# A change to a kernel

A Trainium2 kernel in raw Bass. Each change is traced through the code before it is run; then its result is given, and at the end why.

## The inputs

From the reference program:

~~~python
D_MODEL = 2048
BATCH = 1
SEQ = 256
DEPTH = 2
N_MIXERS = 4
EPS = 1e-6
SSM_D_INNER = 2 * D_MODEL
SSM_HEAD_DIM = 64
SSM_N_HEADS = SSM_D_INNER // SSM_HEAD_DIM
SSM_N_GROUPS = 8
SSM_HEADS_PER_GROUP = SSM_N_HEADS // SSM_N_GROUPS
SSM_D_STATE = 128
SSM_CONV = 4
SSM_CHUNK = 128
SSM_CONV_DIM = SSM_D_INNER + 2 * SSM_N_GROUPS * SSM_D_STATE
SSM_IN_DIM = SSM_D_INNER + SSM_CONV_DIM + SSM_N_HEADS
NSA_N_HEADS = 16
NSA_HEAD_DIM = D_MODEL // NSA_N_HEADS
NSA_KV_GROUPS = 4
NSA_HEADS_PER_GROUP = NSA_N_HEADS // NSA_KV_GROUPS
NSA_KV_DIM = NSA_KV_GROUPS * NSA_HEAD_DIM
NSA_CMP_STRIDE = 16
NSA_CMP_BLOCK = 2 * NSA_CMP_STRIDE
NSA_CMP_HIDDEN = 256
NSA_SEL_BLOCK = 64
NSA_TOP_N = 16
NSA_WINDOW = 512
NSA_Q_BLOCK = 32
NSA_IN_DIM = NSA_N_HEADS * NSA_HEAD_DIM + 6 * NSA_KV_DIM + 3 * NSA_N_HEADS
NSA_FORCE = 1e4
GDN_QK_HEADS = 16
GDN_V_HEADS = 32
GDN_HEAD_DIM = 128
GDN_KEY_DIM = GDN_QK_HEADS * GDN_HEAD_DIM
GDN_VAL_DIM = GDN_V_HEADS * GDN_HEAD_DIM
GDN_CONV = 4
~~~

The reference program's inputs, by name, type and shape:

~~~text
x: float32 [1, 256, 2048]
mix_norm: float32 [2, 2048]
ffn_norm: float32 [2, 2048]
ssm_w_in: float32 [1, 2048, 10304]
ssm_conv_w: float32 [1, 4, 6144]
ssm_conv_b: float32 [1, 6144]
ssm_dt_bias: float32 [1, 64]
ssm_a_log: float32 [1, 64]
ssm_d: float32 [1, 64]
ssm_norm: float32 [1, 4096]
ssm_w_out: float32 [1, 4096, 2048]
nsa_w_in: float32 [1, 2048, 5168]
nsa_q_norm: float32 [1, 128]
nsa_k_norm: float32 [1, 128]
nsa_cmp_pos: float32 [1, 32, 128]
nsa_cmp_k_w1: float32 [1, 4096, 256]
nsa_cmp_k_w2: float32 [1, 256, 128]
nsa_cmp_v_w1: float32 [1, 4096, 256]
nsa_cmp_v_w2: float32 [1, 256, 128]
nsa_w_out: float32 [1, 2048, 2048]
gdn_w_in: float32 [0, 2048, 12352]
gdn_conv_w: float32 [0, 4, 8192]
gdn_a_log: float32 [0, 32]
gdn_dt_bias: float32 [0, 32]
gdn_norm: float32 [0, 128]
gdn_w_out: float32 [0, 4096, 2048]
sgu_w_in: float32 [0, 2048, 8192]
sgu_norm: float32 [0, 4096]
sgu_w_s: float32 [0, 16, 128, 128]
sgu_b_s: float32 [0, 16, 128]
sgu_w_out: float32 [0, 4096, 2048]
ffn_w_gu: float32 [2, 2048, 11264]
ffn_conv_w: float32 [2, 3, 5632]
ffn_conv_b: float32 [2, 5632]
ffn_w_down: float32 [2, 5632, 2048]
~~~

## The kernel

This version passes the check below. Parts that the changes do not touch are left out, as marked.

~~~python
from contextlib import ExitStack
import numpy as np
import concourse.bass as bass
from concourse import mybir
P = 128
T = 256
L = 128
D_TILES = 2048 // P
RING = 4
UNIT = 8
WARM = 12
EPS = 1e-6
GROUPS = 8
GH = 8
HD = 64
XT_G = 4
HEADS = GROUPS * GH
S_TILES = XT_G * GROUPS
FFN_TILES = 5632 // P
KVG = 4
HPG = 4
NCMP = T // 16 - 1
CMP_L = 32
# ... lines 24 to 26 left out
SET_TILES = (0, 8, 4, 12)
SET_BANKS = ((3, 4), (0, 1), (3, 4), (2, 5))
TURN_BANKS = (2, 5, 0, 1)
FOLD_BANK = 6
NEG = -1e30
FLOOR = -1e20
ROWS = 32
# ... lines 34 to 42 left out
CONST = {}
# ... lines 44 to 52 left out
    def __init__(self, before, blocks, tiles, dram, first_tile=0, per_body=2, banks=None, together=1, first_banks=None):
        self.unit0 = before.unit0 + before.units if before else -PLAIN_UNITS
        self.tile0 = before.tile0 + before.tiles if before else 0
        self.blocks, self.tiles, self.dram, self.first = blocks, tiles, dram, first_tile
# ... lines 57 to 73 left out
class Woven(Phase):
# ... lines 75 to 77 left out
        self.order, at = [], 0
# ... lines 79 to 89 left out
    def source(self, v):
# ... lines 91 to 95 left out
        m, at = 9 + SET_TILES[k // 4], (k % 4 * 2 + c) * 2 * P
        return self.dram[m:m + 4, :, at:at + 2 * P].rearrange("m p n -> p m n")
def trunk(nc, x_in, consts_in, head_in, w_ssm_in, w_ssm_out, w_gu0, w_gu1, w_down0, w_down1, w_nsa_in,
# ... lines 99 to 115 left out
    with ctx:
        def sb(name, shape, dt=F32, on=None):
            return (on or ctx).enter_context(nc.sbuf_tensor(name, shape, dt))
        def sem(name):
            return ctx.enter_context(nc.semaphore(name))
# ... lines 121 to 126 left out
        ones = sb("ones", [P, P])
        ident = sb("ident", [P, P])
# ... lines 129 to 131 left out
        rstd = sb("rstd", [P, T])
# ... lines 133 to 136 left out
        with ExitStack() as st:
            with ExitStack() as st2:
                xsq = sb("xsq", [P, D_TILES, T], F32, st2)
                xg = [sb(f"xg{c}", [P, 4, T], F32, st2) for c in range(4)]
                xy = [sb(f"xy{c}", [P, 4, T], F32, st2) for c in range(4)]
                w0 = sb("w0", [P, 2, UNIT * P], F32, st2)
                wdt = sb("wdt", [P, D_TILES, HEADS], F32, st2)
                xss = sb("xss", [P, T], F32, st2)
                dt_two = sb("dt_two", [P, T], F32, st2)
                dt_odd = sb("dt_odd", [HEADS, T], F32, st2)
            y_ssm = sb("y_ssm", [P, S_TILES, 2 * T], F32R, st)
            xf = sb("xf", [P, XT_G, T], F32, st)
            bc = sb("bc", [P, 2, T], F32, st)
            sz = sb("sz", [P, XT_G, T], F32, st)
            xdt = sb("xdt", [P, 2, XT_G * P], F32, st)
            xw = sb("xw", [P, XT_G * P], F32, st)
            sbt = sb("sbt", [P, 3 * L], F32, st)
            wcum = sb("wcum", [P, GH, 2, L], F32, st)
            cex = sb("cex", [P, GH, L], F32, st)
            yz = sb("yz", [P, XT_G, T], F32, st)
            grs = sb("grs", [P, T], F32, st)
            xpad = sb("xpad", [P, 3 + T], F32, st)
            cv = sb("cv", [P, T], F32, st)
            tk = sb("tk", [P, 5, HEADS], F32, st)
            hc = sb("hc", [HEADS, 2], F32, st)
        with ExitStack() as st:
            hid = sb("hid", [P, FFN_TILES, 2 * T], F32R, st)
            gpad = sb("gpad", [P, 2 + T], F32, st)
            gcv = sb("gcv", [P, T], F32, st)
            gact = sb("gact", [P, T], F32, st)
            up = sb("up", [P, T], F32, st)
        with ExitStack() as st:
            with ExitStack() as st2:
                cin = [sb(f"cin{i}", [P, CMP_L * CMP_N], F32R, st2) for i in range(2)]
# ... lines 171 to 180 left out
            vcs = sb("vcs", [ROWS + NCMP, P], F32, st)
# ... lines 182 to 205 left out
            v_st = kv[:, 6:8].rearrange("p a t -> p (a t)")
        pick = ident[:].rearrange("p (h r) -> p h r", r=ROWS)[:, :, 0]
        def q_std_t(G):
            return ps[1 if is_body(G, KVG - 1) else 2][:, 480:480 + 2 * HPG]
        ps = [ctx.enter_context(nc.psum_tensor(f"ps{i}", [P, 2 * T], F32)) for i in range(4)]
        po = ctx.enter_context(nc.psum_tensor("po", [P, 2, 2 * T], F32))
        ps += [po[:, 0], po[:, 1]]
        pq = ctx.enter_context(nc.psum_tensor("pq", [P, 2, 2 * T], F32))
        ps += [pq[:, 0], pq[:, 1]]
        def out_banks(G, h):
            return pq[:, :, 0:L] if is_body(G, KVG - 1) and h == HPG - 1 else po[:, :, h % 2 * L:(h % 2 + 1) * L]
        def bank(p, i, k):
            if p.first_banks and isinstance(i, int) and i == 0:
                return ps[p.first_banks[k]]
            return ps[p.banks[k % len(p.banks)]]
        cum_dram = nc.dram_tensor("cum_scratch", (HEADS, T), F32, kind="Internal").ap()
        raw_landed = [sem(f"raw_landed{i}") for i in range(RING)]
        unit_rounded = sem("unit_rounded")
        unit_split = sem("unit_split")
        unit_used = sem("unit_used")
# ... lines 226 to 241 left out
        dt_done, dt_copied, dt_moved, dt_formed = sem("dt_done"), sem("dt_copied"), sem("dt_moved"), sem("dt_formed")
        dt_abs, dt_exp, dt_step = sem("dt_abs"), sem("dt_exp"), sem("dt_step")
        a_exp, cum_ready, ncum_ready = sem("a_exp"), sem("cum_ready"), sem("ncum_ready")
        wend_ready, cum_stored, tk_formed, tk_ready = sem("wend_ready"), sem("cum_stored"), sem("tk_formed"), sem("tk_ready")
# ... lines 246 to 271 left out
        o_done, pt1_ready, o_rounded, o_ready = sem("o_done"), sem("pt1_ready"), sem("o_rounded"), sem("o_ready")
# ... lines 273 to 291 left out
        def norm_weight(n, m):
            at = CONST["ffn_norm" if n % 2 else "mix_norm"] + n // 2 * D_TILES
            return cst[:, bass.ds(m + at, 1)]
        def is_body(i, n):
            return isinstance(i, int) and i == n
# ... lines 297 to 305 left out
        def _(sp):
# ... lines 307 to 328 left out
            sp.dma_start(wdt[:], w_ssm_in[0].rearrange("p (k c) -> p k c", c=P)[:, :, 0:HEADS]).then_inc(wdt_landed, 16)
# ... lines 330 to 338 left out
        def _(act):
# ... lines 340 to 342 left out
            def round_unit(c, n, i=0, step=0):
# ... lines 344 to 349 left out
                act.activation(w_hi[:, slot, 0:n * P], raw[:, slot, 0:n * P], ACT.Copy).then_inc(unit_rounded, 1)
            def take_cross(p, i, k, n=T):
# ... lines 352 to 356 left out
                act.activation(cross[:, (p.tile0 + k) % 2, 0:n], bank(p, i, k)[:, n:2 * n], ACT.Copy).then_inc(cross_copied, 1)
            def stream_std(n):
# ... lines 359 to 363 left out
                act.activation(rstd[:], total, ACT.Sqrt, scale=1.0 / (times * D_TILES * P), bias=eps[:, 0:1]).then_inc(std_ready, 1)
            for c, (m0, m1) in enumerate(X_PIECES):
# ... lines 366 to 369 left out
            act.dma_start(hc[:], head_in).then_inc(consts_landed, 16)
            def first_high(k):
                act.wait_ge(xy_ready, k + 1)
                act.activation(xn[:, 4 * k:4 * k + 4, 0:T], xy[k][:], ACT.Copy).then_inc(xn_rounded, 1)
# ... lines 374 to 376 left out
            round_unit(1, unit_sizes[1])
            first_high(2)
            first_high(3)
            act.wait_ge(consts_landed, 32)
            def dt_part(v):
                if v == 0:
                    act.wait_ge(dt_done, 1)
                    act.activation(dt_two[:], ps[4][:, 0:T], ACT.Copy).then_inc(dt_copied, 1)
                    act.wait_ge(dt_copied, 1)
                    act.dma_start(dt_odd[:], dt_two[HEADS:2 * HEADS]).then_inc(dt_moved, 16)
                    act.activation(hc[:, 1:2], hc[:, 1:2], ACT.Exp).then_inc(a_exp, 1)
                elif v == 2:
                    act.wait_ge(dt_formed, 1)
                    act.activation(wcum[0:HEADS, 1], wcum[0:HEADS, 0], ACT.Abs).then_inc(dt_abs, 1)
                    act.wait_ge(dt_abs, 1)
                    act.activation(wcum[0:HEADS, 1], wcum[0:HEADS, 1], ACT.Exp, scale=-1.0).then_inc(dt_exp, 1)
                elif v == 11:
                    act.wait_ge(cum_ready, 2)
                    act.activation(wcum[0:HEADS, 6], wcum[0:HEADS, 5], ACT.Copy, scale=-1.0).then_inc(ncum_ready, 1)
                    act.activation(wcum[0:HEADS, 7, 0], wcum[0:HEADS, 5, 0], ACT.Exp, scale=-1.0,
                                   bias=wcum[0:HEADS, 5, 0, L - 1:L]).then_inc(wend_ready, 1)
                elif v == 15:
                    act.wait_ge(tk_formed, 1)
                    act.activation(tk[:], ps[3][:, 0:5 * HEADS].rearrange("p (a h) -> p a h", a=5), ACT.Copy).then_inc(tk_ready, 1)
            def conv_first(p, g, k, c):
                n = 6 * g + c
                act.wait_ge(tile_out, p.tile0 + k + 1 + g * p.per_body)
                act.wait_ge(conv_act, n)
                act.activation(cv[:], xpad[:, 3:3 + T], ACT.Identity, scale=cst[:, bass.ds(n * 4 + (CONST["ssm_conv_w"] + 3), 1)],
# ... lines 406 to 416 left out
            def scan_sbt(g):
                act.wait_ge(turned, g + 1)
                act.activation(sbt[:], ps[4][:, 0:3 * L], ACT.Copy).then_inc(sbt_ready, 1)
            def scan_ecum(g):
                act.wait_ge(cum_landed, 32 * (g + 1))
                act.activation(cex[:], cex[:], ACT.Exp).then_inc(ecum_ready, 1)
# ... lines 423 to 432 left out
            def scan_std(g):
                act.wait_ge(gss_done, g + 1)
                act.activation(grs[:], ps[4][:, 0:T], ACT.Sqrt, scale=1.0 / (XT_G * P), bias=eps[:, 0:1]).then_inc(gstd_ready, 1)
            def scan_round(g):
                act.wait_ge(yn_ready, g + 1)
                act.activation(y_ssm[:, bass.ds(g * XT_G, XT_G), 0:T], yz[:], ACT.Copy).then_inc(y_rounded, 1)
# ... lines 439 to 474 left out
            def weighted(n, m, p):
                act.wait_ge(tile_out, p.tile0 + 1 + m)
                act.activation(xn[:, bass.ds(m, 1), 0:T], resid[:, bass.ds(m, 1)], ACT.Copy, scale=norm_weight(n, m)).then_inc(xn_rounded, 1)
# ... lines 478 to 493 left out
            def ffn(l, p_gu, p_down):
                def body(j, nxt):
                    jj = j + l * FFN_TILES
                    gate_at = 2 if is_body(j, 0) else 1
                    for v in range(4):
# ... lines 499 to 503 left out
                        if v == gate_at + 1:
                            act.wait_ge(tile_out, p_gu.tile0 + 1 + 2 * j)
                            act.wait_ge(gate_act, jj)
                            act.activation(gcv[:], gpad[:, 2:2 + T], ACT.Identity,
                                           scale=cst[:, bass.ds(j * 3 + (CONST["ffn_conv_w"] + 3 * l * FFN_TILES + 2), 1)],
# ... lines 509 to 513 left out
                        if v == 3:
                            take_cross(p_gu, j, 1)
                            act.wait_ge(h_formed, jj + 1)
                            act.activation(hid[:, bass.ds(j, 1), 0:T], up[:].rearrange("p (o t) -> p o t", o=1), ACT.Copy).then_inc(hid_rounded, 1)
# ... lines 518 to 534 left out
            act.activation(gate[:], gate[:], ACT.Exp, scale=-1.0).then_inc(gexp_ready, 1)
            def cin_round(i):
                act.wait_ge(cin_formed, i + 1)
                act.activation(cin[i][:, 0:CMP_L * CMP_N].rearrange("p (l n) -> p l n", l=CMP_L)[:, :, 0:KVG * NCMP],
                               cin_f[i].rearrange("p l g n -> p l (g n)"), ACT.Copy).then_inc(cin_rounded, 1)
# ... lines 540 to 546 left out
            def key_std():
                act.wait_ge(ksq_ready, 2)
                act.activation(krs[:], krs[:], ACT.Sqrt, scale=1.0 / P, bias=eps[:, 0:1]).then_inc(kstd_ready, 1)
            def keys_out():
                act.wait_ge(kqn_ready, 1)
                for n in range(2):
                    for t in range(2):
                        act.wait_ge(k_turned, 2 * n + t + 1)
                        act.activation(keys[n][:, :, t * L:(t + 1) * L], ps[TURN_BANKS[2 * n + t]][:].rearrange("p (g k) -> p g k", g=KVG),
                                       ACT.Copy, scale=kqn[:]).then_inc(k_ready, 1)
            def cmp_copy(i):
                act.wait_ge(unit_used, p.unit0 + p.inner_at[8 * i + 7] + 1)
                act.wait_ge(cin_ready, 2)
                act.activation(halves[i], ps[7][0:CMP_N, 0:T], ACT.Copy).then_inc(cmp_copied, 1)
# ... lines 561 to 658 left out
        def _(pe):
            def gemm_unit(p, i, v, x, n=T):
                k, cut = p.plan(i)[v]
# ... lines 662 to 673 left out
            def blocks(acc, x, kbs, slot, n_blocks, n=T, quarters=False, b0=0, last=True):
                for b, kb in enumerate(kbs, b0):
# ... lines 676 to 679 left out
                    mm = pe.matmul(acc[:, 0:2 * n], w_hi[:, slot, cols], x[:, kb, 0:2 * n], start=False, stop=(kb == n_blocks - 1),
                                   skip_group_check=True)
                if last:
                    mm.then_inc(unit_used, 1)
            def cmp_unit(p, v, u):
# ... lines 685 to 690 left out
                for b in range(4):
# ... lines 692 to 695 left out
                    mm = pe.matmul(acc, rows, lo, start=False, stop=(l == CMP_L - 1))
                mm.then_inc(unit_used, 1)
            def cmp_fold(i):
# ... lines 699 to 701 left out
                for f in range(2):
                    mm = pe.matmul(ps[FOLD_BANK][:, f * KVG * NCMP:(f + 1) * KVG * NCMP], halves[i][:, f * P:(f + 1) * P],
                                   fold[0:CMP_N], start=True, stop=True)
                mm.then_inc(cmp_folded, 1)
            def stream_norm(n):
# ... lines 707 to 710 left out
                pe.matmul(ps[2][:, 0:T], ones[:], ssq[:], start=True, stop=True).then_inc(ssum_done, 1)
# ... lines 712 to 731 left out
            for c, (m0, m1) in enumerate(X_PIECES):
                pe.wait_ge(xsq_ready, c + 1)
                for m in range(m0, m1):
                    mm = pe.matmul(ps[2][m % 4 * ROWS:(m % 4 + 1) * ROWS, 0:T], ones[:, 0:ROWS], xsq[:, m], start=(m < 4), stop=(m >= D_TILES - 4))
                if c < 3:
                    constants(3)
            mm.then_inc(xss_summed, 1)
            def plain_block(kb):
                pe.wait_ge(w0_landed[kb // UNIT], 16)
                pe.wait_ge(xg_ready, kb // 4 + 1)
                return pe.matmul(bank(ph["ssm"], 0, 0)[:, 0:T], w0[:, kb // UNIT, kb % UNIT * P:(kb % UNIT + 1) * P], xg[kb // 4][:, kb % 4],
# ... lines 743 to 745 left out
            pe.matmul(ps[2][:, T:2 * T], ones[:], xss[:], start=True, stop=True).then_inc(ssum_done, 1)
            for kb in range(1, D_TILES):
                mm = plain_block(kb)
            mm.then_inc(tile0_done, 1)
            pe.wait_ge(wdt_landed, 16)
            for kb in range(D_TILES):
                mm = pe.matmul(ps[4][kb % 2 * HEADS:(kb % 2 + 1) * HEADS, 0:T], wdt[:, kb], xg[kb // 4][:, kb % 4],
                               start=(kb < 2), stop=(kb >= D_TILES - 2))
            mm.then_inc(dt_done, 1)
            constants(1)
            p = ph["ssm"]
            for c in range(2):
                pe.wait_ge(unit_split, c + 1)
                blocks(bank(p, 0, 1), xn, range(8 * c, 8 * c + 8), c, p.blocks, quarters=True)
            pe.wait_ge(ident_set, 1)
            def turn_dt():
                pe.wait_ge(ncum_ready, 1)
                pe.wait_ge(wend_ready, 1)
                for a, src in enumerate((wcum[0:HEADS, 4, 0], wcum[0:HEADS, 4, 1], wcum[0:HEADS, 6, 0], wcum[0:HEADS, 6, 1],
                                         wcum[0:HEADS, 7, 0])):
                    mm = pe.transpose(ps[3][:, a * HEADS:(a + 1) * HEADS], src, ident[0:HEADS, 0:HEADS])
                mm.then_inc(tk_formed, 1)
            def scan_turn(g):
                pe.wait_ge(conv_act, 6 * g + 6)
                pe.wait_ge(tk_ready, 1)
                pe.wait_ge(xdt_ready, g)
                pe.wait_ge(gstd_ready, g)
                pe.wait_ge(yz_step, 2 * g)
                for c in range(2):
                    cut = slice(c * L, (c + 1) * L)
                    for t in range(XT_G):
                        pe.transpose(ps[2 + c][:, t * P:(t + 1) * P], xf[:, t, cut], ident[:])
                pe.matmul(ps[4][:, 0:2 * L], bc[:, 0, 0:L], bc[:, 1], start=True, stop=True)
                pe.matmul(ps[4][:, 2 * L:3 * L], bc[:, 0, L:T], bc[:, 1, L:T], start=True, stop=True).then_inc(turned, 1)
            def scan_y(g):
# ... lines 781 to 783 left out
                for h in range(GH):
                    y = ps[2 + h // 4][HD * (h % 2):HD * (h % 2 + 1), (h // 2 % 2) * T:(h // 2 % 2 + 1) * T]
                    xh = slice(h * HD, (h + 1) * HD)
                    pe.matmul(y[:, 0:L], xdt[:, 0, xh], wcum[:, h, 0], start=True, stop=True)
                    pe.matmul(y[:, L:T], xdt[:, 1, xh], wcum[:, h, 1], start=True, stop=False)
                    mm = pe.matmul(y[:, L:T], xw[:, xh], cex[:, h], start=False, stop=True)
                mm.then_inc(y_done, 1)
            def scan_sumsq(g):
                pe.wait_ge(sq_summed, g + 1)
                pe.matmul(ps[4][:, 0:T], ones[:], xdt[:, 0, 0:T], start=True, stop=True).then_inc(gss_done, 1)
# ... lines 794 to 837 left out
            def set_unit(p, v, k, c):
# ... lines 839 to 845 left out
                for b in range(2):
                    kb = 2 * u + b
                    hi, lo = (w[:, slot].rearrange("p (m k n) -> p m k n", m=4, k=2)[:, :, b] for w in (w_hi, w_lo))
                    for t, acc in enumerate(accs):
# ... lines 850 to 852 left out
                        mm = pe.matmul(acc, x_lo, hi, start=False, stop=(kb == D_TILES - 1), skip_group_check=True)
                mm.then_inc(unit_used, 1)
            def turn_keys():
                pe.wait_ge(kt_ready, 1)
                for n in range(2):
                    for t in range(2):
                        for g in range(KVG):
                            mm = pe.transpose(ps[TURN_BANKS[2 * n + t]][:, g * L:(g + 1) * L], kt[n][:, (t * KVG + g) * P:(t * KVG + g + 1) * P],
                                              ident[:])
                        mm.then_inc(k_turned, 1)
# ... lines 863 to 872 left out
            def compressed():
                pe.wait_ge(w2_landed, 16)
                pe.wait_ge(chid_ready, 2)
                for m in range(2):
                    mm = pe.matmul(ps[6][:, 0:KVG * NCMP], w2[:, m], chid[:, m], start=(m == 0), stop=(m == 1))
                mm.then_inc(kcmp_done, 1)
                for g in range(KVG):
                    for m in range(2):
                        mm = pe.matmul(ps[7][0:NCMP, g * P:(g + 1) * P], chid[:, 2 + m, g * NCMP:(g + 1) * NCMP], w2[:, 2 + m],
                                       start=(m == 0), stop=(m == 1))
                mm.then_inc(vcmp_done, 1)
            def turn_gates():
                pe.wait_ge(gexp_ready, 1)
                pe.wait_ge(vcmp_out, 1)
                for c in range(2):
                    mm = pe.transpose(ps[7][:, c * 48:(c + 1) * 48], gate[0:48, c * L:(c + 1) * L], ident[0:48, 0:48])
                mm.then_inc(gt_done, 1)
            kvf, kcf = kv[:].rearrange("p a t -> p (a t)"), kc[:].rearrange("p g n -> p (g n)")
            def query_sums(G):
# ... lines 892 to 894 left out
                for h in range(HPG):
                    mm = pe.matmul(ps[6][h * ROWS:(h + 1) * ROWS, 0:T], ones[:, 0:ROWS], qsq[:, h], start=True, stop=True)
                mm.then_inc(qss_done, 1)
            def turn_query_roots(G):
# ... lines 899 to 901 left out
                for c in range(2):
                    mm = pe.matmul(q_std_t(G)[:, c * HPG:(c + 1) * HPG], psq[:, c * L:(c + 1) * L], pick, start=True, stop=True)
                mm.then_inc(qstd_turned, 1)
            def scores(G, h):
# ... lines 906 to 913 left out
                mm = pe.matmul(ps[3][:, L:3 * L], q_st[:, h, L:T], kvf[:, bass.ds((G + 16) * T, T)], start=True, stop=True)
                mm.then_inc(scores_done, 1)
            def turn_probs(G, h):
# ... lines 917 to 920 left out
                for b in range(2):
                    for a in range(3):
                        mm = pe.transpose(ps[6 + b][:, a * L:(a + 1) * L], prs[u][:, b, a * L:(a + 1) * L], ident[:])
                    if b == 0:
                        pe.transpose(ps[6][0:ROWS + NCMP, 3 * L:4 * L], prc[:, u].rearrange("p c n -> p (c n)")[:, 0:ROWS + NCMP], ident[:])
                mm.then_inc(turned_p, 1)
            def outputs(G, h):
                o, pth = out_banks(G, h), pts[h % 2]
                pe.wait_ge(staged, G + 1)
                pe.wait_ge(pt0_ready, G * HPG + (h + 1))
                pe.wait_ge(pt1_ready, G * HPG + (h + 1))
                if not isinstance(G, int) or 1 <= G * HPG + h < D_TILES - 1:
                    pe.wait_ge(o_ready, G * HPG + h)
                for b in range(2):
                    for c, a, cut in ((0, 0, slice(0, L)), (1, 0, slice(L, T)), (1, 1, slice(T, 3 * L))):
                        pe.matmul(o[:, c], v_st[:, (2 * b + a) * P:(2 * b + a + 1) * P], pth[:, b, cut], start=(a + b == 0), stop=False)
                for c in range(2):
                    at = slice(c * ROWS, c * ROWS + NCMP)
                    mm = pe.matmul(o[:, c], vcs[at], pth[at, 0, 3 * L:4 * L], start=False, stop=True)
                mm.then_inc(o_done, 1)
            def before(G, v):
                if v == 0:
                    outputs(G, 2)
                if v == 1:
                    pe.wait_ge(qstd_ready, G + 2)
                    turn_probs(G, 3)
                if v == 3:
                    outputs(G, 3)
# ... lines 949 to 957 left out
            def q_body(g):
                if is_body(g, 1):
                    pe.wait_ge(k_ready, 5)
                for v in range(ph["q"].body):
# ... lines 962 to 975 left out
                    elif v == 3:
                        pe.wait_ge(ksq_ready, 3)
                        pe.matmul(ps[6][:, P:P + KVG * NCMP], ones[:], kcsq, start=True, stop=True).then_inc(kss_done, 1)
# ... lines 979 to 1025 left out
        def _(dve):
            TT, TS, STT = dve.tensor_tensor, dve.tensor_scalar, dve.scalar_tensor_tensor
            def split_unit(c, n, i=0, step=0):
# ... lines 1029 to 1032 left out
                TT(w_lo[:, slot, 0:n * P], raw[:, slot, 0:n * P], w_hi[:, slot, 0:n * P].bitcast(F32), ALU.subtract).then_inc(unit_split, 1)
            def tile_sum(p, i, k, dst, n=T):
                dve.wait_ge(cross_copied, crosses(p) + k + 1 + i * p.per_body)
                summed = TT(dst, bank(p, i, k)[:, 0:n], cross[:, (p.tile0 + k) % 2, 0:n], ALU.add)
                if p.tile0 in SCALED:
                    summed.then_inc(raw_sum, 1)
                    dve.wait_ge(raw_sum, SCALED[p.tile0] + k + 1 + i * p.per_body)
                    TT(dst, dst, rstd[:] if len(dst.shape) == 2 else rstd[:].unsqueeze(1), ALU.mult).then_inc(tile_out, 1)
                else:
                    summed.then_inc(tile_out, 1)
            def stream_rstd(n):
# ... lines 1044 to 1046 left out
                dve.reciprocal(rstd[:], rstd[:]).then_inc(rstd_ready, 1)
# ... lines 1048 to 1051 left out
            def scaled(k):
                TT(xy[k][:], xg[k][:], rstd[:].unsqueeze(1).broadcast_to([P, 4, T]), ALU.mult).then_inc(xy_ready, 1)
            def rest(k):
                dve.wait_ge(xn_rounded, k + 1)
                TT(xn[:, 4 * k:4 * k + 4, T:2 * T], xy[k][:], xn[:, 4 * k:4 * k + 4, 0:T].bitcast(F32), ALU.subtract).then_inc(xn_ready, 1)
            dve.wait_ge(gains_landed, 16)
            for c, (m0, m1) in enumerate(X_PIECES):
                dve.wait_ge(x_landed[c], 16)
                for m in range(m0, m1):
                    last = TS(xg[m // 4][:, m % 4], resid[:, m], col("mix_norm", m), None, ALU.mult)
# ... lines 1062 to 1071 left out
            rest(1)
            scaled(2)
            scaled(3)
            rest(2)
            split_unit(1, unit_sizes[1])
            rest(3)
            dve.wait_ge(consts_landed, 32)
            def dt_in():
                dve.wait_ge(dt_copied, 1)
                dve.wait_ge(dt_moved, 16)
                link(TT(h[7], dt_two[0:HEADS], dt_odd[:], ALU.add))
                link(TT(h[7], h[7], rstd[0:HEADS], ALU.mult))
                TS(h[0], h[7], hc[:, 0:1], None, ALU.add).then_inc(dt_formed, 1)
                dve.wait_ge(dt_formed, 1)
                TS(h[4], h[0], 0.0, None, ALU.max)
            step = [0]
            h = [wcum[0:HEADS, k].rearrange("p c l -> p (c l)") for k in range(GH)]
            def link(ins):
                step[0] += 1
                ins.then_inc(dt_step, 1)
                dve.wait_ge(dt_step, step[0])
            def dt_part(v):
                if v == 0:
                    dve.wait_ge(dt_exp, 1)
                    link(TS(h[2], h[1], 2.0, None, ALU.add))
                    link(dve.reciprocal(h[2], h[2]))
                if v == 1:
                    link(TT(h[2], h[2], h[1], ALU.mult))
                    link(TT(h[3], h[2], h[2], ALU.mult))
                    link(TS(h[1], h[3], 1.0 / 19, None, ALU.mult))
                if 2 <= v <= 5:
                    for k in (12 - 2 * v, 11 - 2 * v):
                        link(STT(h[1], h[1], 1.0 / (2 * k + 1), h[3], ALU.add, ALU.mult))
                if v == 6:
                    link(STT(h[1], h[1], 1.0, h[2], ALU.add, ALU.mult))
                    link(STT(h[4], h[1], 2.0, h[4], ALU.mult, ALU.add))
                if v == 7:
                    dve.wait_ge(a_exp, 1)
                    link(TS(h[6], h[4], hc[:, 1:2], -1.0, ALU.mult, ALU.mult))
                    for c in range(2):
                        dve.tensor_tensor_scan(wcum[0:HEADS, 5, c], ones[0:HEADS, 0:L], wcum[0:HEADS, 6, c], 0.0,
                                               ALU.mult, ALU.add).then_inc(cum_ready, 1)
            def conv_pad(p, g, k):
                if is_body(g, 0) and k == 0:
                    dve.wait_ge(tile0_done, 1)
                    TT(xpad[:, 3:3 + T], bank(p, g, k)[:, 0:T], rstd[:], ALU.mult).then_inc(tile_out, 1)
                    return
                dve.wait_ge(conv_tap, 3 * (6 * g + k))
                tile_sum(p, g, k, xpad[:, 3:3 + T])
            def conv_tap_of(g, k, j):
                n = 6 * g + k
# ... lines 1123 to 1126 left out
                STT(cv[:], xpad[:, j:j + T], cst[:, bass.ds(n * 4 + (CONST["ssm_conv_w"] + j), 1)], cv[:], ALU.mult, ALU.add).then_inc(conv_tap, 1)
            def per_head(a, g):
                return tk[:, a, bass.ds(g * GH, GH)].unsqueeze(2).broadcast_to([P, GH, HD])
            def scan_xdt(g):
# ... lines 1131 to 1133 left out
                for c in range(2):
                    last = TT(xdt[:, c].rearrange("p (h d) -> p h d", h=GH), ps[2 + c][:].rearrange("p (h d) -> p h d", h=GH), per_head(c, g), ALU.mult)
                last.then_inc(xdt_ready, 1)
                dve.wait_ge(xdt_ready, g + 1)
                TT(xw[:].rearrange("p (h d) -> p h d", h=GH), xdt[:, 0].rearrange("p (h d) -> p h d", h=GH), per_head(4, g), ALU.mult).then_inc(xw_ready, 1)
# ... lines 1139 to 1144 left out
            def scan_yz(g):
# ... lines 1146 to 1153 left out
                TT(yz[:], yz[:], sz[:], ALU.mult).then_inc(yz_step, 1)
# ... lines 1155 to 1161 left out
            def scan_rest(g):
                dve.wait_ge(y_rounded, g + 1)
                TT(y_ssm[:, bass.ds(g * XT_G, XT_G), T:2 * T], yz[:], y_ssm[:, bass.ds(g * XT_G, XT_G), 0:T].bitcast(F32), ALU.subtract).then_inc(y_ready, 1)
# ... lines 1165 to 1199 left out
            def last_scan_urgent(v):
                if v == 3:
                    scan_w(GROUPS - 1)
                if v == 7:
                    dve.wait_ge(ysq_ready, GROUPS)
                    TT(xdt[:, 0], xdt[:, 0], xdt[:, 1], ALU.add).then_inc(sq_half, 1)
                    dve.wait_ge(sq_half, GROUPS)
                    TT(xdt[:, 0, 0:T], xdt[:, 0, 0:T], xdt[:, 0, T:2 * T], ALU.add).then_inc(sq_summed, 1)
            def weighted_rest(n, m):
                flat = lambda a: a.rearrange("p o t -> p (o t)")
                dve.wait_ge(xn_rounded, XN_READY[n] - D_TILES + 1 + m)
                STT(flat(xn[:, bass.ds(m, 1), T:2 * T]), flat(resid[:, bass.ds(m, 1)]), norm_weight(n, m),
                    flat(xn[:, bass.ds(m, 1), 0:T]).bitcast(F32), ALU.mult, ALU.subtract).then_inc(xn_ready, 1)
            def out_tiles(p, n):
                def body(i, nxt):
                    for v in range(p.body):
# ... lines 1216 to 1225 left out
                        if v in p.ends(i):
# ... lines 1227 to 1230 left out
                            if p is ph["down1"]:
                                dve.wait_ge(unit_used, p.unit0 + v + 1 + i * p.body)
                                TT(row, row, bank(p, i, k)[:, T:2 * T], ALU.add).then_inc(resid_step, 1)
                                dve.wait_ge(resid_step, RESID[p.tile0] + k + 1 + i * p.per_body)
                                TT(row, bank(p, i, k)[:, 0:T], row, ALU.add).then_inc(tile_out, 1)
                                continue
                            dve.wait_ge(cross_copied, crosses(p) + k + 1 + i * p.per_body)
                            TT(row, row, cross[:, t], ALU.add).then_inc(resid_step, 1)
                            dve.wait_ge(resid_step, RESID[p.tile0] + k + 1 + i * p.per_body)
                            TT(row, bank(p, i, k)[:, 0:T], row, ALU.add).then_inc(tile_out, 1)
# ... lines 1241 to 1244 left out
            def ffn(l, p_gu, p_down):
                dve.memset(gpad[:, 0:2], 0.0).then_inc(gpad_set, 1)
                dve.wait_ge(gpad_set, l + 1)
                def body(j, nxt):
                    jj = j + l * FFN_TILES
                    gate_at = 2 if is_body(j, 0) else 1
                    for v in range(4):
# ... lines 1252 to 1257 left out
                        if v == gate_at + 1:
                            dve.wait_ge(gconv_begun, jj + 1)
                            for a in (1, 0):
                                STT(gcv[:], gpad[:, a:a + T], cst[:, bass.ds(j * 3 + (CONST["ffn_conv_w"] + 3 * l * FFN_TILES + a), 1)],
                                    gcv[:], ALU.mult, ALU.add).then_inc(gtap, 1)
                                if a:
                                    dve.wait_ge(gtap, jj * 2 + 1)
                        if v == 3:
# ... lines 1266 to 1269 left out
                            TT(up[:], up[:], gact[:], ALU.mult).then_inc(h_formed, 1)
                            dve.wait_ge(hid_rounded, jj + 1)
                            row = hid[:, bass.ds(j, 1)].rearrange("p o t -> p (o t)")
                            TT(row[:, T:2 * T], up[:], row[:, 0:T].bitcast(F32), ALU.subtract).then_inc(hid_ready, 1)
# ... lines 1274 to 1330 left out
            def mask(G, h):
# ... lines 1332 to 1337 left out
                TT(prc[:, u, :, 0:NCMP], ps[2][:, 0:2 * (NCMP + L)].rearrange("p (c n) -> p c n", c=2)[:, :, 0:NCMP], mskc[:], ALU.add).then_inc(cmp_masked, 1)
                for b in range(2):
                    for c, cut in enumerate((slice(0, L), slice(L, 3 * L))):
                        at = cut.start + (0 if b else (c + 1) * NCMP)
# ... lines 1342 to 1346 left out
            def shift(G, h):
# ... lines 1348 to 1353 left out
                STT(nm[:, h].rearrange("p (b c) -> p b c", b=3), mx[:, h].rearrange("p (b c) -> p b c", b=3), -1.0,
                    rq[:, :, h:h + 1].rearrange("p c o -> p o c").broadcast_to([P, 3, 2]), ALU.mult, ALU.mult).then_inc(nm_ready, 1)
            def normalise(G, h):
# ... lines 1357 to 1363 left out
                TT(cf[:, h].rearrange("p (b c) -> p b c", b=3), den[:, h].rearrange("p (b c) -> p b c", b=3),
                   gate_t[:].rearrange("p c (b h) -> p b c h", b=3)[:, :, :, bass.ds(H, 1)].rearrange("p b c o -> p b (c o)"),
                   ALU.mult).then_inc(cf_ready, 1)
# ... lines 1367 to 1376 left out
            def o_rest(G, h):
# ... lines 1378 to 1380 left out
                TT(lo, out_banks(G, h), hi.bitcast(F32), ALU.subtract).then_inc(o_ready, 1)
# ... lines 1382 to 1399 left out
            def q_body(g):
# ... lines 1401 to 1406 left out
                for v in range(p.body):
# ... lines 1408 to 1422 left out
                    elif v == 5:
# ... lines 1424 to 1427 left out
                        STT(kc[:, :, 0:NCMP], by_group[0], kqn[:], by_group[1], ALU.mult, ALU.mult).then_inc(k_ready, 1)
                    elif v == 6:
                        dve.wait_ge(gt_done, 1)
                        TS(gate_t[:].rearrange("p c h -> p (c h)"), ps[7][:, 0:96], 1.0, None, ALU.add).then_inc(gsig_step, 1)
# ... lines 1432 to 1473 left out
        def _(pool):
            pool.memset(ones[:], 1.0).then_inc(ones_set, 1)
            pool.memset(ident[:], 0.0).then_inc(ident_zero, 1)
            pool.wait_ge(ident_zero, 1)
            pool.affine_select(out=ident[:], in_=ident[:], compare_op=ALU.not_equal, fill=1.0, base=0, pattern=[[-1, P]],
                               channel_multiplier=1).then_inc(ident_set, 1)
            def stream_squares(n, p):
                def ready(m):
                    pool.wait_ge(tile_out, p.tile0 + 1 + m)
                def add(m):
                    ready(m)
                    row = resid[:, bass.ds(m, 1)].rearrange("p o t -> p (o t)")
                    pool.wait_ge(ssq_step, D_TILES * (n - 1) + m)
                    pool.tensor_tensor(psq[:], row, row, ALU.mult).then_inc(sq_formed, 1)
                    pool.wait_ge(sq_formed, (D_TILES - 1) * (n - 1) + m)
                    pool.tensor_tensor(ssq[:], ssq[:], psq[:], ALU.add).then_inc(ssq_step, 1)
                ready(0)
                pool.tensor_tensor(ssq[:], resid[:, 0], resid[:, 0], ALU.mult).then_inc(ssq_step, 1)
                loop(pool, 1, D_TILES, add)
            pool.wait_ge(consts_landed, 32)
            pool.wait_ge(cum_ready, 2)
            pool.dma_start(cum_dram, wcum[0:HEADS, 5].rearrange("p c l -> p (c l)")).then_inc(cum_stored, 16)
            pool.wait_ge(cum_stored, 16)
            pool.wait_ge(tk_ready, 1)
            def sum_squares(g):
                pool.wait_ge(ysq_ready, g + 1)
                pool.tensor_tensor(xdt[:, 0], xdt[:, 0], xdt[:, 1], ALU.add).then_inc(sq_half, 1)
                pool.wait_ge(sq_half, g + 1)
                pool.tensor_tensor(xdt[:, 0, 0:T], xdt[:, 0, 0:T], xdt[:, 0, T:2 * T], ALU.add).then_inc(sq_summed, 1)
            def scan(g):
                pool.wait_ge(y_done, g)
                pool.dma_start(wcum[:].rearrange("p h c l -> p h (c l)"), cum_dram[bass.ds(g * GH, GH), :].partition_broadcast(P)).then_inc(cum_landed, 16)
                pool.dma_start(cex[:], cum_dram[bass.ds(g * GH, GH), L:T].partition_broadcast(P)).then_inc(cum_landed, 16)
                if not is_body(g, 0):
# ... lines 1508 to 1511 left out
                pool.tensor_tensor(yz[:], xf[:], cst[:, bass.ds(g * XT_G + CONST["ssm_d"], XT_G)].unsqueeze(2).broadcast_to([P, XT_G, T]),
                                   ALU.mult).then_inc(xd_ready, 1)
                def mask(c):
                    return pool.affine_select(out=wcum[:, :, c], in_=wcum[:, :, c], compare_op=ALU.is_ge, fill=NEG, base=0,
                                              pattern=[[0, GH], [1, L]], channel_multiplier=-1)
# ... lines 1517 to 1520 left out
                pool.tensor_tensor(cex[:], cex[:], sbt[:, L:2 * L].unsqueeze(1).broadcast_to([P, GH, L]), ALU.mult).then_inc(cex_ready, 1)
# ... lines 1522 to 1540 left out
            def stage(G):
                pool.wait_ge(o_done, G * HPG)
                pool.tensor_copy(v_st, kvt[:, bass.ds(G, 1)].rearrange("p o a d -> p (o a d)"))
                pool.tensor_copy(vcs[:], vcn[:, bass.ds(G, 1)].rearrange("p o d -> p (o d)")).then_inc(staged, 1)
            def query_squares(g):
                for h in range(HPG):
                    pool.wait_ge(tile_out, ph["q"].tile0 + (h + 1) + g * HPG)
                    pool.wait_ge(qss_done, g)
                    pool.tensor_tensor(qsq[:, h], q_st[:, h], q_st[:, h], ALU.mult).then_inc(qsq_ready, 1)
# ... lines 1550 to 1570 left out
def kernel(**inputs):
# ... lines 1572 to 1579 left out
    for g in range(GROUPS):
        xs = slice(x_at + g * XT_G * P, x_at + (g + 1) * XT_G * P)
# ... lines 1582 to 1584 left out
    ssm_in = blocks_of(np.concatenate(parts, axis=1))
# ... lines 1586 to 1588 left out
    nsa_in = blocks_of(np.concatenate([padded(w[:, nq + nkv:]), w[:, nq:nq + nkv], w[:, :nq]], axis=1))
    gate_up = [t for j in range(FFN_TILES) for t in (j, FFN_TILES + j)]
    conv_w = np.moveaxis(a["ssm_conv_w"][0].reshape(4, -1, P), 0, 1)[conv_tiles]
    ffn_w = np.moveaxis(a["ffn_conv_w"].reshape(2, 3, FFN_TILES, P), 1, 2)
    consts = np.concatenate([
        columns(a["mix_norm"]), columns(a["ffn_norm"]), columns(conv_w),
        columns(a["ssm_conv_b"][0].reshape(-1, P)[conv_tiles]), columns(np.repeat(a["ssm_d"][0], HD)),
        columns(a["ssm_norm"][0]), columns(ffn_w), columns(a["ffn_conv_b"]), columns(a["nsa_q_norm"][0]),
        columns(a["nsa_k_norm"][0]), columns(a["nsa_cmp_pos"][0])], axis=1)
    arrays = {
        "x_in": a["x"][0].reshape(T, D_TILES, P).transpose(2, 1, 0),
        "consts_in": consts,
        "head_in": np.stack([a["ssm_dt_bias"][0], a["ssm_a_log"][0]], axis=1),
        "w_ssm_in": ssm_in,
        "w_ssm_out": blocks_of(a["ssm_w_out"][0]),
        "w_gu0": blocks_of(a["ffn_w_gu"][0], gate_up),
        "w_gu1": blocks_of(a["ffn_w_gu"][1], gate_up),
        "w_down0": blocks_of(a["ffn_w_down"][0]),
        "w_down1": blocks_of(a["ffn_w_down"][1]),
        "w_nsa_in": nsa_in,
        "w_cmp": np.concatenate([blocks_of(a["nsa_cmp_k_w1"][0]), blocks_of(a["nsa_cmp_v_w1"][0])], axis=0),
        "w_cmp2": np.stack([a[n][0][m * P:(m + 1) * P] for n in ("nsa_cmp_k_w2", "nsa_cmp_v_w2") for m in range(2)], axis=1),
        "w_nsa_out": blocks_of(a["nsa_w_out"][0]),
    }
    arrays = {k: np.ascontiguousarray(v) for k, v in arrays.items()}
# ... lines 1614 to 1621 left out
~~~

## The check

Each version is built for the chip and then run in the instruction-level simulator with its race detector on. The run must end, and the outputs must be finite and agree with the reference within bounds. A version can fail by a data race, a semaphore race, a deadlock, NaN or inf, wrong values, a read of memory that it has not written, or a refusal by the build. The simulator fills memory that was never written with NaN and refuses most reads of bytes that still belong to an earlier tile.

## Change 1, to the kernel above

~~~diff
--- before.py
+++ after.py
@@ -213,7 +213,8 @@
         pq = ctx.enter_context(nc.psum_tensor("pq", [P, 2, 2 * T], F32))
         ps += [pq[:, 0], pq[:, 1]]
         def out_banks(G, h):
-            return pq[:, :, 0:L] if is_body(G, KVG - 1) and h == HPG - 1 else po[:, :, h % 2 * L:(h % 2 + 1) * L]
+            bank = pq[:, 1, 0:T] if is_body(G, KVG - 1) and h == HPG - 1 else po[:, h % 2, 0:T]
+            return bank.rearrange("p (c l) -> p c l", c=2)
         def bank(p, i, k):
             if p.first_banks and isinstance(i, int) and i == 0:
                 return ps[p.first_banks[k]]
@@ -932,11 +933,12 @@
                 if not isinstance(G, int) or 1 <= G * HPG + h < D_TILES - 1:
                     pe.wait_ge(o_ready, G * HPG + h)
                 for b in range(2):
-                    for c, a, cut in ((0, 0, slice(0, L)), (1, 0, slice(L, T)), (1, 1, slice(T, 3 * L))):
-                        pe.matmul(o[:, c], v_st[:, (2 * b + a) * P:(2 * b + a + 1) * P], pth[:, b, cut], start=(a + b == 0), stop=False)
+                    for a, cs, cut in ((0, slice(0, 2), slice(0, T)), (1, slice(1, 2), slice(T, 3 * L))):
+                        pe.matmul(o[:, cs], v_st[:, (2 * b + a) * P:(2 * b + a + 1) * P], pth[:, b, cut].rearrange("p (c l) -> p c l", l=L),
+                                  start=(a + b == 0), stop=False, skip_group_check=True)
                 for c in range(2):
                     at = slice(c * ROWS, c * ROWS + NCMP)
-                    mm = pe.matmul(o[:, c], vcs[at], pth[at, 0, 3 * L:4 * L], start=False, stop=True)
+                    mm = pe.matmul(o[:, c], vcs[at], pth[at, 0, 3 * L:4 * L], start=False, stop=True, skip_group_check=True)
                 mm.then_inc(o_done, 1)
             def before(G, v):
                 if v == 0:
~~~

### Trace

1. Hunks in order.
 - `out_banks`: the `[P, 2, 128]` result was one half in each bank of `po` (banks 4 and 5) or `pq` (6 and 7). It is now columns 0:256 of one bank, 4 + h % 2, or bank 7 for head 15. `rearrange("p (c l) -> p c l", c=2)` gives `[P, 2, 128]`.
 - `outputs`, value loop: three matmuls per b become two. The a=0 one writes both c halves from `pth[:, b, 0:T]`; `skip_group_check=True` is added.
 - `outputs`, compressed loop: the two matmuls keep their operands and gain the flag. No semaphore is altered.

2. Shapes. For a=0, `cut` is 0:256, rearranged with l=128 to `[P, 2, 128]`, against `o[:, 0:2]` of `[P, 2, 128]`. For a=1, `cut` is 256:384, giving `[P, 1, 128]` against `o[:, 1:2]`. An output of 256 fp32 is 1 KiB, inside one 2 KiB bank. The shapes are legal.

3. Values. Before, c=0 took v(2b) with 0:L, and c=1 took v(2b) with L:T plus v(2b+1) with T:3L. After, v(2b) multiplies 0:T into both halves and v(2b+1) multiplies T:3L into c=1. The same products land in the same halves.

4. Does a start clear a sibling's partial sum, now that both halves share a bank? `start=(a + b == 0)` is true only at b=0, a=0, and that matmul writes all 256 columns. Every later one has `start=False`, so c=0 receives 1+1+1 contributions and c=1 receives 2+2+1, all onto set bits. There is one start per head, so no bits are lost.

5. Do head turns overlap in a bank? Heads 1 to 14 wait `o_ready` >= G * HPG + h: head 1 waits 1, head 2 waits 2, head 14 waits 14. `o_rest` raises it with the subtract that reads `out_banks(G, h)`, so head 2 enters bank 4 after head 0 was read. Head 0 has no such wait and now touches columns 128:256 of bank 4. Those were used by earlier sets; the code that empties them is left out, but head 0 comes behind `pt0_ready` and `pt1_ready`, well into the q phase. No printed line shows a late reader there.

6. Head 15 goes to bank 7, columns 0:256. `turn_probs(3, 3)` filled bank 7 columns 0:384, and `outputs(3, 3)` waits `pt0_ready` and `pt1_ready` at 16. The copy lines themselves are left out, but both banks 6 and 7 were already overwritten under those waits, and bank 7 alone is a subset.

7. Readers. `TT(lo, out_banks(G, h), hi.bitcast(F32), ...)` still sees `[P, 2, 128]` with one PSUM input. That is legal for VectorE.

8. Can the two compressed matmuls collide, now that both write one bank? `at = slice(c * ROWS, c * ROWS + NCMP)` is partitions 0:15 for c=0 and 32:47 for c=1. Both `vcs[at]` and `pth[at, 0, 3 * L:4 * L]` start there, so the contraction occupies row group 0 and then row group 1 of the array. The Trainium skill's TensorE page says the tile row comes from where the operands start in SBUF, and that matmuls in distinct row groups run concurrently, starting about 4 ns apart.

9. Destinations before: `o[:, 0]` in bank 4 and `o[:, 1]` in bank 5, so the row tiles wrote different banks. After, for head 0 they are bank 4 columns 0:128 and 128:256, each on all 128 partitions. The Trainium skill's PSUM page says different row tiles cannot access the same bank at the same time, that software must order them, and that disjoint columns do not help: two such writes into one bank × quadrant raise a collision at 4 or more fp32 columns. Here there are 128.

10. Does anything separate them? The loop body is only the two `pe.matmul` calls; `mm.then_inc(o_done, 1)` follows the second, and no wait stands between. The matmul before c=0 contracts 128 rows and so shares its row group; only the c=0 and c=1 pair is disjoint. In-order completion does not keep them apart while both stream. The pair recurs for all 16 heads.

11. Other printed PE writes to one bank differ in kind: `ps[2][m % 4 * ROWS:...]` and `ps[4][kb % 2 * HEADS:...]` move the column tile with full-height contraction, and `turn_dt` and `turn_gates` keep source partitions at 0. None of them sets two row tiles on one bank.

12. Weighing: arithmetic, bits, shapes and cross-engine waits close. The finding is the unordered pair of row-tile writes into one bank, met at head 0. The forecast is a PSUM bank conflict reported as a data race; the remaining doubt is whether the detector tracks TensorE against itself.

Verdict before the run: it fails with a data race (chance of passing: 24 in 100).

### Result

The version failed with a data race.

~~~text
PsumBankConflict: PSUM bank conflict (core 0): PE WRITE(po) and the earlier PE WRITE(po) both use PSUM bank 4, partitions 0-31, and nothing orders them: the earlier instruction is PE instruction #9209 and engine PE is only synchronized with PE instructions through #9184. PSUM collision: two Tensor Engine matmuls from different row tiles (stationary operands at SBUF partitions 0 and 32, tiling mode 32x128) write the same PSUM bank quadrant (partitions 0-127 and 0-127) without ordering. The PE array runs different row tiles of one tiling mode concurrently; on trn2 this is NRT error 1004 (PSUM_COLLISION) at 4 or more fp32 columns per matmul and silently wrong sums at 1-2 columns.
Prior Instruction I-8458 :  PE Matmult out=[dt.float32@po_set:[[1024, 128], [1, 128]]] in=[dt.float32@kv_set+2432:[[6144, 15], [1, 128]], dt.float32@vcs_set:[[128, 15], [1, 128]]] start_tensor_calc=False stop_tensor_calc=True tile_size=(32, 128) tile_position=(0, 0) 
Current Instruction I-8459 :  PE Matmult out=[dt.float32@po_set+128:[[1024, 128], [1, 128]]] in=[dt.float32@kv_set+199040:[[6144, 15], [1, 128]], dt.float32@vcs_set+4096:[[128, 15], [1, 128]]] start_tensor_calc=False stop_tensor_calc=True tile_size=(32, 128) tile_position=(32, 0)  update:S[o_done]++1
~~~

## Trying a fix

Steps 8 to 10 found this. I-8458 is c=0 at SBUF partition 0, I-8459 is c=1 at partition 32, `tile_size=(32, 128)` for both; both write bank 4, synchronization reaching only #9184. A repair can complete c=0 before c=1; no other printed pair needs it.

~~~diff
--- before.py
+++ after.py
@@ -272,4 +272,5 @@
         den_step, cf_ready, probs_ready, turned_p, pt0_ready = sem("den_step"), sem("cf_ready"), sem("probs_ready"), sem("turned_p"), sem("pt0_ready")
         o_done, pt1_ready, o_rounded, o_ready = sem("o_done"), sem("pt1_ready"), sem("o_rounded"), sem("o_ready")
+        o_half = sem("o_half")
         def loop(eng, first, n, body):
             if n > first:
@@ -940,4 +941,7 @@
                     at = slice(c * ROWS, c * ROWS + NCMP)
                     mm = pe.matmul(o[:, c], vcs[at], pth[at, 0, 3 * L:4 * L], start=False, stop=True, skip_group_check=True)
+                    if c == 0:
+                        mm.then_inc(o_half, 1)
+                        pe.wait_ge(o_half, G * HPG + (h + 1))
                 mm.then_inc(o_done, 1)
             def before(G, v):
~~~

The c=0 matmul raises `o_half` once per head, and TensorE waits for G * HPG + (h + 1), 1 to 16, before c=1, so the two row tiles are ordered. Each later increment follows the wait, and nothing c=0 needs stands behind it. `o_done` keeps its counts. The risks are the semaphore total, since left-out lines declare more, and a left-out reader of bank 4 or 7 hidden so far. Both look small. Chance of passing: 88 in 100.

The patched version passed the check.

The run confirms that the wait on `o_half` orders the pair and that no printed or left-out reader of banks 4, 5 and 7 raised a second fault in the simulator; the patched version was not run on a chip. The patch cures the fault: every hunk of the change stays. It gives up the overlap of the two compressed matmuls of each head, 16 times.

## Why change 1 failed

The rule that decides the case is on the PSUM page of the Trainium skill: matmuls from different row tiles may not write one bank × quadrant at the same time, and disjoint columns do not excuse them.

The kernel before the change ran the same two row tiles with no wait between. What protected them was `out_banks`, which spanned both banks of `po` (or `pq`), so c=0 and c=1 wrote different banks.

The fault is not the simulator's alone: the skill page reports error 1004 measured for such writes at 4 or more columns. This kernel on a chip: not run.

The trace in hindsight. Steps 8 to 10 decided it, and they hold.

One phrase of step 6 is loose: "bank 7 alone is a subset". By bank it is. By column it is not: before, head 15 wrote columns 0:128 of banks 6 and 7; after, it writes 0:256 of bank 7, so 128:256 is new for `outputs`.

Steps 5 and 6 leaned on left-out code for who empties banks 4 and 7. The patched version keeps the new layout and passed, so the check found no fault there.

The result settles step 12's doubt: the detector does test TensorE against itself. "Met at head 0" is only likely, since the message names bank 4 and no head.

To carry over. When a change packs matmul outputs from separate PSUM banks into one bank, check the start partitions of the operands of neighbouring matmuls: different row tiles of one tiling mode writing one bank × quadrant need an ordering, and disjoint columns do not supply it.
